# A change to a kernel

A Trainium2 kernel in raw Bass. Each change is traced through the code before it is run; then its result is given, and at the end why.

## The inputs

From the reference program:

~~~python
D_MODEL = 1024
BATCH = 1
SEQ = 2048
DEPTH = 1
CHUNK = 64
Q_BLOCK = 128
N_MIXERS = 3
D_FF = 4 * D_MODEL
EPS = 1e-6
A_HEADS = 8
A_HEAD_DIM = D_MODEL // (2 * A_HEADS)
A_V_DIM = 2 * A_HEAD_DIM
POOL_WINDOWS = (2, 4, 8, 16)
POOL_GROUP = D_MODEL // len(POOL_WINDOWS)
C_HEADS = 8
C_HEAD_DIM = D_MODEL // C_HEADS
C_KV_HEADS = 2
IDX_HEADS = 8
IDX_DIM = 64
TOPK_MAX = 256
C_SPLIT_SIZES = (C_HEADS * C_HEAD_DIM, C_KV_HEADS * C_HEAD_DIM, C_KV_HEADS * C_HEAD_DIM,
                 IDX_HEADS * IDX_DIM, IDX_DIM, IDX_HEADS)
C_IN = sum(C_SPLIT_SIZES)
kernel_name = "hybrid_diffattn_pool_dsa_trunk"
_drawn_inputs = setup_inputs
def setup_inputs(seed: int = 0) -> dict:
    key = jax.random.key(seed)
    ks = jax.random.split(key, 24)
    f32 = jnp.float32
    nA, nB, nC = _n_layers_of(0), _n_layers_of(1), _n_layers_of(2)
    def w(k, shape, fan_in, gain=1.0):
        return jax.random.normal(k, shape, f32) * (gain * fan_in ** -0.5)
    def g(k, shape):
        return 1.0 + 0.02 * jax.random.normal(k, shape, f32)
    def lam(k, shape):
        return 0.1 * jax.random.normal(k, shape, f32)
    return {
        "x": jax.random.normal(ks[0], (BATCH, SEQ, D_MODEL), f32),
        "norm1_g": g(ks[1], (DEPTH, D_MODEL)),
        "norm2_g": g(ks[2], (DEPTH, D_MODEL)),
        "a_w_in": w(ks[3], (nA, D_MODEL, 3 * D_MODEL), D_MODEL),
        "a_q_norm_g": g(ks[4], (nA, A_HEAD_DIM)),
        "a_k_norm_g": g(ks[5], (nA, A_HEAD_DIM)),
        "a_lambda_q1": lam(ks[6], (nA, A_HEAD_DIM)),
        "a_lambda_k1": lam(ks[7], (nA, A_HEAD_DIM)),
        "a_lambda_q2": lam(ks[8], (nA, A_HEAD_DIM)),
        "a_lambda_k2": lam(ks[9], (nA, A_HEAD_DIM)),
        "a_subln_g": g(ks[10], (nA, A_V_DIM)),
        "a_w_out": w(ks[11], (nA, A_HEADS * A_V_DIM, D_MODEL), A_HEADS * A_V_DIM, 0.5),
        "b_w_group": w(ks[12], (nB, len(POOL_WINDOWS), POOL_GROUP, POOL_GROUP), POOL_GROUP),
        "b_scale": g(ks[13], (nB, D_MODEL)),
        "c_w_in": w(ks[14], (nC, D_MODEL, C_IN), D_MODEL),
        "c_q_norm_g": g(ks[15], (nC, C_HEAD_DIM)),
        "c_k_norm_g": g(ks[16], (nC, C_HEAD_DIM)),
        "c_w_out": w(ks[17], (nC, C_HEADS * C_HEAD_DIM, D_MODEL), C_HEADS * C_HEAD_DIM, 0.5),
        "mlp_w1": w(ks[18], (DEPTH, D_MODEL, D_FF), D_MODEL),
        "mlp_w2": w(ks[19], (DEPTH, D_FF, D_MODEL), D_FF, 0.5),
    }
def setup_inputs(seed=0):
    import zlib
    import numpy as np
    out = dict(_drawn_inputs(seed))
    spreads = {}
    factors = {'norm1_g': 3.651,
     'norm2_g': 4.854,
     'a_q_norm_g': 7.743,
     'a_k_norm_g': 6.673,
     'a_lambda_q1': 5.427,
     'a_lambda_k2': 8.0,
     'a_subln_g': 6.43}
    for name, (base, spread) in spreads.items():
        noise = np.random.default_rng([zlib.crc32(name.encode()), seed]).standard_normal(out[name].shape)
        drawn = base * np.exp(spread * noise) if base else spread * noise
        out[name] = __import__('jax').numpy.asarray(drawn.astype(out[name].dtype))
    for name, factor in factors.items():
        out[name] = (out[name] * factor).astype(out[name].dtype)
    return out
~~~

## The kernel

This version passes the check below. Parts that the changes do not touch are left out, as marked.

~~~python
from contextlib import ExitStack
import concourse.bass as bass
from concourse import mybir
F32 = mybir.dt.float32
F32R = mybir.dt.float32r
BF16 = mybir.dt.bfloat16
ACT = mybir.ActivationFunctionType
ALU = mybir.AluOpType
AX = mybir.AxisListType
P = 128
S, D, DFF = 2048, 1024, 4096
H, DH = 8, 64
HD = 2 * DH
NT = S // P
KT = D // P
HALF = KT // 2
BANK = 512
TPB = BANK // P
# ... lines 19 to 30 left out
def late_banks(j):
    return bank_order(j)[len(early_banks(j)):]
# ... lines 33 to 44 left out
FIRST, MIDDLE, LAST, END = "first", "middle", "last", "end"
def turn_order(kind):
    order = []
    for j in range({END: 1}.get(kind, NT)):
        qk = [("qk", j - 1)] if kind in ((FIRST, MIDDLE) if j else (MIDDLE, LAST)) else []
        p = [("p", j - 1, n) for n in range(banks_of_tile(j - 1))] if kind != FIRST or j else []
        order += p[:1] + qk + p[1:] if j else qk + p
    return order
# ... lines 53 to 57 left out
def attention_steps(nc, x, norm1_g, w_in, q_g, k_g, lambdas, w_out, o_dram, u_t, w_out_raw, w_out_hi, w_out_lo):
    with ExitStack() as ctx:
# ... lines 60 to 71 left out
        k_hi = sb("k_hi", [P, 2, S], F32R)
        k_lo = sb("k_lo", [P, 2, S], F32R)
# ... lines 74 to 89 left out
        g_k = sb("g_k", [P, 1])
# ... lines 91 to 117 left out
        turn = ps("turn", [P, 2, BANK])
# ... lines 119 to 134 left out
        q_hi_set, k_hi_set, q_lo_set, k_lo_set = (
            sem("q_hi_set"), sem("k_hi_set"), sem("q_lo_set"), sem("k_lo_set"))
# ... lines 137 to 161 left out
        def act_split_weights(act, hp, pieces=range(4)):
            if positive(hp):
                act.wait_ge(proj_half, hp * 2 * NT)
            for n in pieces:
                act.wait_ge(w_loaded[n % 2], (hp * 2 + n // 2 + 1) * 48)
                act.activation(w_piece(w_hi, n), raw_piece(n), ACT.Copy).then_inc(w_hi_set, 1)
        def low_weights(engine, hp, n):
            engine.wait_ge(w_hi_set, hp * 4 + n + 1)
            engine.tensor_tensor(w_piece(w_lo, n), raw_piece(n), w_piece(w_hi, n).bitcast(F32), ALU.subtract)\
                .then_inc(w_lo_set[n % 2], 1)
        def act_split_u(act, hp, j, half):
# ... lines 173 to 176 left out
            act.activation(u_hi[:, kts, :], u_t[:, t, kts, :], ACT.Copy).then_inc(u_hi_set, 1)
        def pool_split_u(pool, hp, j, half):
# ... lines 179 to 181 left out
            pool.tensor_tensor(u_lo[:, kts, :], u_t[:, t, kts, :], u_hi[:, kts, :].bitcast(F32), ALU.subtract)\
                .then_inc(u_lo_set, 1)
        def pe_project(pe, hp, j, half):
            n = hp * NT + j
            if half == 0 and positive(n):
                pe.wait_ge(qkv_kept, n)
            if j == 0:
                for slot in range(2):
                    pe.wait_ge(w_lo_set[slot], hp * 2 + 1 + half)
            pe.wait_ge(u_lo_set, 2 * n + half + 1)
            for kt in range(half * HALF, (half + 1) * HALF):
                for a, w in ((u_hi, w_hi), (u_hi, w_lo), (u_lo, w_hi)):
                    last = pe.matmul(proj[:, 0:3 * HD], a[:, kt, :], w[:, kt, :],
                                     start=(kt == 0 and a is u_hi and w is w_hi),
                                     stop=(kt == KT - 1 and a is u_lo))
            last.then_inc(proj_half, 1)
        def act_keep_qkv(act, hp, j):
# ... lines 199 to 203 left out
            act.activation(qkv[:, j % 2, :], proj[:, 0:3 * HD], ACT.Copy).then_inc(qkv_kept, 1)
        def act_square_qk(act, hp, j):
            n = hp * NT + j
            act.wait_ge(qkv_kept, n + 1)
            if positive(n):
                act.wait_ge(qk_summed, n)
            act.activation(qk_sq[:, :], qkv[:, j % 2, 0:2 * HD], ACT.Square, scale=DH ** -0.5)\
               .then_inc(qk_squared, 1)
        def act_v(act, hp, j):
            t = NT - 1 - j % NT
            if not (isinstance(hp, int) and hp == 0):
                act.wait_ge(pv_done, (hp - 1) * GROUPS + group_index(j, banks_of_tile(j)))
            act.activation(v_s[:, t, 0:HD], qkv[:, j % 2, 2 * HD:3 * HD], ACT.Copy).then_inc(v_hi_set, 1)
        def low_v(engine, hp, j):
            t, n = NT - 1 - j % NT, hp * NT + j
            engine.wait_ge(v_hi_set, n + 1)
            engine.tensor_tensor(v_s[:, t, HD:2 * HD], qkv[:, j % 2, 2 * HD:3 * HD],
                                 v_s[:, t, 0:HD].bitcast(F32), ALU.subtract).then_inc(v_lo_set, 1)
        def dve_sum_qk(dve, hp, j):
            n = hp * NT + j
            dve.wait_ge(qk_squared, n + 1)
            if positive(n):
                dve.wait_ge(qk_var_set, n)
            dve.tensor_reduce(qk_ss[:, :], qk_sq[:, :].rearrange("p (g d) -> p g d", g=4), AX.X, ALU.add)\
               .then_inc(qk_summed, 1)
        def pool_project(pool, hp, j):
            n = hp * NT + j
            pool.wait_ge(qk_summed, n + 1)
            if positive(n):
                pool.wait_ge(qk_rs_set, n)
            pool.tensor_tensor(qk_var[:, :], qk_ss[:, :], eps[:, :], ALU.add).then_inc(qk_var_set, 1)
            pool.wait_ge(qk_var_set, n + 1)
            if positive(n):
                pool.wait_ge(qk_normed, n)
            pool.tensor_tensor(qk_rs[:, :], qk_var[:, :], minus_half[:, :], ALU.pow).then_inc(qk_rs_set, 1)
        def norm_qk(engine, hp, j):
            n = hp * NT + j
            engine.wait_ge(qk_rs_set, n + 1)
            if positive(n):
                engine.wait_ge(qk_turned, n)
            engine.tensor_tensor(
                qk_nat[:, :, :, :],
                qkv[:, j % 2, 0:2 * HD].rearrange("p (g d) -> p g d", g=4).unsqueeze(2)
                .to_broadcast([P, 4, 2, DH]),
                qk_rs[:, :].unsqueeze(2).unsqueeze(3).to_broadcast([P, 4, 2, DH]),
                ALU.mult).then_inc(qk_normed, 1)
        def pe_turn_qk(pe, hp, j, slot):
            n = hp * NT + j
            pe.wait_ge(qk_normed, n + 1)
            for g in range(4):
                last = pe.transpose(turn[:, slot, g * P:(g + 1) * P],
                                    qk_nat[:, g, :, :].rearrange("p a d -> p (a d)"), ident[:, :])
            last.then_inc(qk_turned, 1)
        def turned(slot, g, rows=slice(0, P)):
            return turn[rows, slot, g * 2 * P:(g + 1) * 2 * P].rearrange("p (m r) -> p m r", m=2)
        def act_turned_qk(act, hp, j, slot):
            t, n = NT - 1 - j % NT, hp * NT + j
            rows = slice(t * P, (t + 1) * P)
# ... lines 262 to 279 stand in the diff
                for j in range(2):
                    sp.dma_start(x_in[:, j, :], x[(NT - 1 - j) * P:(NT - j) * P, :]).then_inc(x_loaded[j], 16)
                sp.dma_start(g1_row, norm1_g.to_broadcast([P, D])).then_inc(g1_loaded, 16)
                load_weights(sp, 0, (0, 1))
                with nc.allow_non_contiguous_dma("gains and lambdas, once"):
                    for half in range(2):
                        sp.dma_start(g_q_raw[half * DH:(half + 1) * DH, :], q_g.rearrange("a d -> d a"))\
                          .then_inc(consts_loaded, 16)
                        sp.dma_start(g_k[half * DH:(half + 1) * DH, :], k_g.rearrange("a d -> d a"))\
                          .then_inc(consts_loaded, 16)
                    for n, v in enumerate(lambdas):
                        sp.dma_start(lam_v[:, n, :], v.to_broadcast([P, DH])).then_inc(consts_loaded, 16)
                load_weights(sp, 0, (2, 3))
                for j in range(2, NT):
                    sp.wait_ge(u_normed, j - 1)
                    sp.dma_start(x_in[:, j % 2, :], x[(NT - 1 - j) * P:(NT - j) * P, :])\
                      .then_inc(x_loaded[j % 2], 16)
            @block.gpsimd
            def _(pool):
                pool.memset(ident[:, :], 0.0).then_inc(ident_set, 1)
                pool.wait_ge(ident_set, 1)
                pool.affine_select(out=ident[:, :], in_=ident[:, :], compare_op=ALU.not_equal, fill=1.0,
                                   base=0, pattern=[[-1, P]], channel_multiplier=1).then_inc(ident_set, 1)
                pool.memset(minus_half[:, :], -0.5).then_inc(ident_set, 1)
                pool.memset(eps[:, :], EPS).then_inc(ident_set, 1)
                def x_factor(j):
                    pool.wait_ge(x_squared, j + 1)
                    pool.tensor_tensor(x_var[:, j % 2:j % 2 + 1], x_ss[:, j % 2:j % 2 + 1], eps[:, 0:1], ALU.add)\
                        .then_inc(x_var_set, 1)
                    pool.wait_ge(x_var_set, j + 1)
                    if j >= 2:
                        pool.wait_ge(u_normed, j - 1)
                    pool.tensor_tensor(x_rs[:, j % 2:j % 2 + 1], x_var[:, j % 2:j % 2 + 1],
                                       minus_half[:, 0:1], ALU.pow).then_inc(x_rs_set, 1)
                pool.wait_ge(ident_set, 4)
                x_factor(0)
                x_factor(1)
                low_weights(pool, 0, 0)
                for half in range(2):
                    pool_split_u(pool, 0, 0, half)
                low_weights(pool, 0, 2)
                for j in range(NT):
                    if j + 2 < NT:
                        x_factor(j + 2)
                    if j + 1 < NT:
                        for half in range(2):
                            pool_split_u(pool, 0, j + 1, half)
                    pool_project(pool, 0, j)
            @block.scalar
            def _(act):
                def x_square(j):
                    act.wait_ge(x_loaded[j % 2], 16 * (j // 2 + 1))
                    if j >= 1:
                        act.wait_ge(x_squared, j)
                    if j >= 2:
                        act.wait_ge(x_var_set, j - 1)
                    act.activation(x_junk, x_in[:, j % 2, :], ACT.Square, scale=D ** -0.5,
# ... lines 337 to 361 left out
            def _(dve):
                def u_norm(j):
                    dve.wait_ge(x_rs_set, j + 1)
                    if j >= 2:
                        dve.wait_ge(u_turned, j - 1)
                    dve.scalar_tensor_tensor(u_nat[:, j % 2, :], x_in[:, j % 2, :], x_rs[:, j % 2:j % 2 + 1],
                                             g1_row, ALU.mult, ALU.mult).then_inc(u_normed, 1)
                def u_keep(j):
                    dve.wait_ge(u_turned, j + 1)
                    dve.tensor_copy(u_t[:, NT - 1 - j, :, :].rearrange("p a b -> p (a b)"),
                                    scores[:, 2 * (j % 2):2 * (j % 2) + 2, :].rearrange("p a b -> p (a b)"))\
                       .then_inc(u_kept, 1)
                for par in range(2):
                    dve.memset(o_sum[:, par, :], 0.0).then_inc(o_stored[par], 16)
                dve.wait_ge(g1_loaded, 16)
                u_norm(0)
                u_norm(1)
                u_keep(0)
                low_weights(dve, 0, 1)
                dve.memset(mask_l[:, :], 0.0).then_inc(consts_set, 1)
                dve.memset(mask_r[:, :], 0.0).then_inc(consts_set, 1)
                dve.wait_ge(consts_set, 2)
                dve.memset(mask_l[0:1, 0:DH], 1.0).then_inc(consts_set, 1)
                dve.memset(mask_r[0:1, :], MASKED).then_inc(consts_set, 1)
                dve.wait_ge(consts_loaded, 16 * 8)
                dve.tensor_tensor(lam_w[:, :, :], lam_v[:, 0::2, :], lam_v[:, 1::2, :], ALU.mult)\
                   .then_inc(consts_set, 1)
                dve.tensor_scalar(g_q[:, :], g_q_raw[:, :], SCALE, None, ALU.mult).then_inc(consts_set, 1)
                dve.wait_ge(consts_set, 6)
                dve.tensor_reduce(lam_s[:, :], lam_w[:, :, :], AX.X, ALU.add).then_inc(lam_step, 1)
                dve.wait_ge(lam_step, 2)
                dve.tensor_tensor(lam_d[:, :], lam_e[:, 1:2], lam_e[:, 0:1], ALU.subtract).then_inc(lam_step, 1)
                dve.wait_ge(lam_step, 3)
                dve.tensor_scalar(neg_lam[:, :], lam_d[:, :], LAMBDA_INIT, None, ALU.subtract)\
                   .then_inc(lam_step, 1)
                low_weights(dve, 0, 3)
                for j in range(NT):
                    if j + 1 < NT:
                        u_keep(j + 1)
                    if j:
                        norm_qk(dve, 0, j - 1)
                    if j + 2 < NT:
                        u_norm(j + 2)
                    if j:
                        dve_turned_qk(dve, 0, j - 1, (j - 1) % 2)
                    dve_sum_qk(dve, 0, j)
                    low_v(dve, 0, j)
                norm_qk(dve, 0, NT - 1)
                dve_turned_qk(dve, 0, NT - 1, (NT - 1) % 2)
            @block.tensor
            def _(pe):
                def turn_u(j):
                    pe.wait_ge(u_normed, j + 1)
                    if j >= 2:
                        pe.wait_ge(u_kept, j - 1)
                    for kt in range(KT):
                        last = pe.transpose(scores[:, 2 * (j % 2) + kt // TPB, (kt % TPB) * P:(kt % TPB + 1) * P],
                                            u_nat[:, j % 2, kt * P:(kt + 1) * P], ident[:, :])
# ... lines 420 to 426 stand in the diff
                for j in range(NT):
                    if j + 1 < NT:
                        turn_u(j + 1)
                    for half in range(2):
                        pe_project(pe, 0, j, half)
                    if j:
                        turn_qk(j - 1)
                turn_qk(NT - 1)
        fills = {kind: turn_order(kind) for kind in (FIRST, MIDDLE, LAST, END)}
        assert all(len(fills[kind]) % 2 == 0 for kind in (FIRST, MIDDLE)) and NT % 2 == 0
        fills[END] = ([None] if len(fills[LAST]) % 2 else []) + fills[END]
        def slot_of(kind, what):
            return fills[kind].index(what) % 2
        def wait_slot(pe, h, kind, what):
            at, order = fills[kind].index(what), fills[kind]
            if at < 2 and kind == FIRST:
                return
            if at < 2:
                order = [(w[0], w[1] - NT) + w[2:] for w in fills[LAST if kind == END else MIDDLE][-2:]]
                if kind == END and None in fills[END]:
                    at -= 1
                last = order[at]
            else:
                last = order[at - 2]
# ... lines 451 to 457 stand in the diff
                n = bank_order(j).index(bank)
                if m == 1:
                    pe.wait_ge(exp_done, h * SCORED + score_index(j, 0, n) + 1)
                elif j:
                    before = bank_order(j - 1).index(bank)
# ... lines 463 to 468 stand in the diff
                masked = bank == banks_of(j) - 1
                if masked:
                    pe.matmul(scores[:, bank, width - DH:width], mask_l[:, :], mask_r[:, :],
                              start=True, stop=False, skip_group_check=True)
                pe.matmul(scores[:, bank, 0:width], q, k_hi[:, m, keys], start=not masked, stop=False,
                          skip_group_check=True)
                last = pe.matmul(scores[:, bank, 0:width], q, k_lo[:, m, keys], start=False, stop=True,
                                 skip_group_check=True)
                last.then_inc(scored, 1)
        def dve_max(dve, h, j, m, banks):
            par = j % 2
            for bank in banks:
                n = bank_order(j).index(bank)
                dve.wait_ge(scored, h * SCORED + score_index(j, m, n) + 1)
                dve.tensor_reduce(mx[:, par, m, n:n + 1], scores[:, bank, 0:bank_width(j, bank)], AX.X, ALU.max)\
                   .then_inc(bank_max, 1)
        def dve_bias(dve, h, j, m):
            par, nb = j % 2, banks_of(j)
            dve.wait_ge(bank_max, h * SCORED + score_index(j, m, nb))
            dve.tensor_reduce(bias[:, par, m:m + 1], mx[:, par, m, 0:nb], AX.X, ALU.max, negate=True)\
               .then_inc(bias_set, 1)
        def act_exps(act, h, j, m, banks):
            par = j % 2
            if banks[0] == banks_of(j) - 1:
                act.wait_ge(bias_set, h * 2 * NT + 2 * j + m + 1)
                if m == 0 and positive(h * GROUPS + group_index(j - 1, 0)):
                    act.wait_ge(p_turned, h * GROUPS + group_index(j - 1, 0))
                if m == 1 and positive(h * GROUPS + groups_before(j)):
                    act.wait_ge(combined, h * GROUPS + groups_before(j))
            for bank in banks:
                n, width = bank_order(j).index(bank), bank_width(j, bank)
                dst = (p_all[:, par, :] if m == 0 else p1)[:, bank * BANK:bank * BANK + width]
                act.activation(dst, scores[:, bank, 0:width], ACT.Exp, bias=bias[:, par, m:m + 1],
                               accum_out=z_part[:, par, m, n:n + 1]).then_inc(exp_done, 1)
        def group_columns(j, n):
            bank = bank_order(j % NT)[n]
            return slice(bank * BANK, bank * BANK + bank_width(j % NT, bank))
        def dve_coefficient(dve, h, j):
            par, nb = j % 2, banks_of_tile(j)
            dve.wait_ge(exp_done, h * SCORED + 2 * group_index(j, nb))
            dve.tensor_reduce(z[:, par, :], z_part[:, par, :, 0:nb], AX.X, ALU.add).then_inc(z_summed, 1)
            dve.wait_ge(z_summed, h * NT + j + 1)
            dve.reciprocal(rz[:, par, :], z[:, par, :]).then_inc(z_inverted, 1)
            dve.wait_ge(z_inverted, h * NT + j + 1)
            dve.tensor_scalar(neg_c[:, par:par + 1], z[:, par, 0:1], rz[:, par, 1:2], neg_lam[:, :],
                              ALU.mult, ALU.mult).then_inc(c_set, 1)
        def dve_combine(dve, h, j):
            par = j % 2
            dve.wait_ge(c_set, h * NT + j + 1)
            for bank in bank_order(j % NT):
                cols = slice(bank * BANK, bank * BANK + bank_width(j % NT, bank))
                dve.scalar_tensor_tensor(p_all[:, par, cols], p1[:, cols], neg_c[:, par:par + 1],
                                         p_all[:, par, cols], ALU.mult, ALU.add).then_inc(combined, 1)
        def pe_turn_p(pe, h, kind, j, n):
            bank = bank_order(j % NT)[n]
            pe.wait_ge(combined, h * GROUPS + group_index(j, n) + 1)
            wait_slot(pe, h, kind, ("p", j, n))
            slot = slot_of(kind, ("p", j, n))
            for c in range(bank_width(j % NT, bank) // P):
                at = bank * BANK + c * P
                last = pe.transpose(turn[:, slot, c * P:(c + 1) * P], p_all[:, j % 2, at:at + P], ident[:, :])
            last.then_inc(p_turned, 1)
        def act_turned_p(act, h, kind, j, n):
# ... lines 532 to 536 left out
            act.activation(pt_hi[:, g % 2, 0:width], turn[:, slot_of(kind, ("p", j, n)), 0:width], ACT.Copy)\
               .then_inc(pt_hi_set, 1)
        def dve_turned_p(dve, h, kind, j, n):
# ... lines 540 to 542 left out
            dve.tensor_tensor(pt_lo[:, g % 2, 0:width], turn[:, slot_of(kind, ("p", j, n)), 0:width],
                              pt_hi[:, g % 2, 0:width].bitcast(F32), ALU.subtract).then_inc(pt_lo_set, 1)
        def pe_values(pe, h, j, n):
# ... lines 546 to 552 left out
            for c in range(tiles):
# ... lines 554 to 556 left out
                last = pe.matmul(o_acc[:, 0:HD], pt_lo[:, g % 2, c * P:(c + 1) * P], v[:, 0:HD], start=False,
                                 stop=(n == nb - 1 and c == tiles - 1), skip_group_check=True)
            last.then_inc(pv_done, 1)
        def act_output_low(act, h, j):
            par, a = j % 2, h * NT + j
            act.wait_ge(pv_done, h * GROUPS + group_index(j, banks_of_tile(j)))
            act.wait_ge(z_inverted, a + 1)
            act.activation(o_tmp[:, par, :], o_acc[:, HD:2 * HD], ACT.Copy, scale=rz[:, par, 0:1])\
               .then_inc(o_low_set, 1)
        def dve_output(dve, h, j):
            par, a = j % 2, h * NT + j
            dve.wait_ge(o_low_set, a + 1)
            dve.wait_ge(o_stored[par], 16 * (h * (NT // 2) + j // 2 + 1))
            dve.scalar_tensor_tensor(o_sum[:, par, :], o_acc[:, 0:HD], rz[:, par, 0:1], o_tmp[:, par, :],
                                     ALU.mult, ALU.add).then_inc(o_summed, 1)
        def act_square_output(act, h, j):
            par, a = j % 2, h * NT + j
            act.wait_ge(o_summed, a + 1)
            act.activation(o_tmp[:, par, :], o_sum[:, par, :], ACT.Square, scale=HD ** -0.5,
                           accum_out=o_ss[:, par:par + 1])\
               .then_inc(o_squared, 1)
        def pool_output(pool, h, j):
            par, a = j % 2, h * NT + j
            pool.wait_ge(o_squared, a + 1)
            pool.tensor_tensor(o_var[:, par:par + 1], o_ss[:, par:par + 1], eps[:, 0:1], ALU.add)\
                .then_inc(o_var_set, 1)
            pool.wait_ge(o_var_set, a + 1)
            pool.tensor_tensor(o_rs[:, par:par + 1], o_var[:, par:par + 1], minus_half[:, 0:1], ALU.pow)\
                .then_inc(o_rs_set, 1)
        def act_norm_output(act, h, j):
            par, a = j % 2, h * NT + j
            act.wait_ge(o_rs_set, a + 1)
            act.activation(o_sum[:, par, :], o_sum[:, par, :], ACT.Copy, scale=o_rs[:, par:par + 1])\
               .then_inc(o_normed, 1)
        def store_outputs(sp, h, tiles):
            cols = bass.ds(h * HD if isinstance(h, int) else sp.snap(h * HD), HD)
            for j in tiles:
                t = NT - 1 - j
                sp.wait_ge(o_normed, h * NT + j + 1)
                sp.dma_start(o_dram[t * P:(t + 1) * P, cols], o_sum[:, j % 2, :])\
                  .then_inc(o_stored[j % 2], 16)
        def run_heads(engine, head):
            head(0, FIRST)
            with engine.Fori(1, H - 1) as h:
                head(h, MIDDLE)
            head(H - 1, LAST)
            head(H, END)
        def steps(kind):
            for j in range(2 if kind == END else NT):
                scoring, projecting = kind != END, kind in (FIRST, MIDDLE)
                yield (j, scoring, projecting,
                       projecting if j else kind in (MIDDLE, LAST),
                       kind != FIRST if j == 0 else kind != END,
                       kind != FIRST or j >= 2)
        def pe_head(pe, h, kind):
            for j, scoring, projecting, projected, one_back, two_back in steps(kind):
                order = bank_order(j)
                def turn_qk():
                    wait_slot(pe, h, kind, ("qk", j - 1))
                    pe_turn_qk(pe, h + 1, j - 1, slot_of(kind, ("qk", j - 1)))
                if scoring:
                    pe_scores(pe, h, j, 0, late_banks(j) if j else order[:-1])
                if two_back:
                    pe_values(pe, h, j - 2, banks_of_tile(j - 2) - 1)
                if projected and j == 0:
                    turn_qk()
                if scoring and j == 0:
                    pe_scores(pe, h, j, 0, order[-1:])
                if projecting:
                    pe_project(pe, h + 1, j, 0)
                if one_back:
                    pe_turn_p(pe, h, kind, j - 1, 0)
                if scoring:
                    pe_scores(pe, h, j, 1, order)
                if projected and j:
                    turn_qk()
                if projecting:
                    pe_project(pe, h + 1, j, 1)
                if one_back:
                    for n in range(1, banks_of_tile(j - 1)):
                        pe_turn_p(pe, h, kind, j - 1, n)
                        if scoring and n >= 2:
                            pe_scores(pe, h, j + 1, 0, early_banks(j + 1)[n - 2:n - 1])
                        pe_values(pe, h, j - 1, n - 1)
        def act_head(act, h, kind):
            for j, scoring, projecting, projected, one_back, two_back in steps(kind):
                nb = banks_of_tile(j - 1)
                order = bank_order(j)
                if projecting and j == 0:
                    act_split_weights(act, h + 1, (0, 1))
                if two_back:
                    act_output_low(act, h, j - 2)
                if projecting and j == 0:
                    for half in range(2):
                        act_split_u(act, h + 1, 0, half)
                if projected and j == 0:
                    act_turned_qk(act, h + 1, j - 1, slot_of(kind, ("qk", j - 1)))
                if projecting and j == 0:
                    act_split_weights(act, h + 1, (2,))
                if scoring:
                    act_exps(act, h, j, 0, order)
                if projecting and j == 0:
                    act_split_weights(act, h + 1, (3,))
                if one_back:
                    act_turned_p(act, h, kind, j - 1, 0)
                if two_back:
                    act_square_output(act, h, j - 2)
                if two_back and (kind in (FIRST, MIDDLE) or (kind == LAST and j < 2)):
                    act_v(act, h + 1, j - 2)
                if projecting and j < NT - 1:
                    act_split_u(act, h + 1, j + 1, 0)
                if projected and j:
                    act_turned_qk(act, h + 1, j - 1, slot_of(kind, ("qk", j - 1)))
                if two_back:
                    act_norm_output(act, h, j - 2)
                if scoring:
                    act_exps(act, h, j, 1, order[:2])
                if projecting and j and nb <= 2:
                    act_keep_qkv(act, h + 1, j)
                    act_square_qk(act, h + 1, j)
                if one_back and nb > 1:
                    act_turned_p(act, h, kind, j - 1, 1)
                if scoring and order[2:]:
                    act_exps(act, h, j, 1, order[2:])
                if one_back and nb > 2:
                    act_turned_p(act, h, kind, j - 1, 2)
                if projecting and (j == 0 or nb > 2):
                    act_keep_qkv(act, h + 1, j)
                    act_square_qk(act, h + 1, j)
                if projecting and j < NT - 1:
                    act_split_u(act, h + 1, j + 1, 1)
                if one_back and nb > 3:
                    act_turned_p(act, h, kind, j - 1, 3)
                if kind == LAST and j >= NT - KT:
                    act.wait_ge(w_out_loaded, 16 * KT)
                    act.activation(w_out_hi[:, j - (NT - KT), :], w_out_raw[:, j - (NT - KT), :],
                                   ACT.Copy).then_inc(w_out_hi_set, 1)
        def dve_head(dve, h, kind):
            for j, scoring, projecting, projected, one_back, two_back in steps(kind):
                nb = banks_of_tile(j - 1)
# ... lines 697 to 710 stand in the diff
                    if nb > 3:
                        dve_coefficient(dve, h, j - 1)
                    dve_combine(dve, h, j - 1)
                if two_back:
                    dve_output(dve, h, j - 2)
                if projected and j == 0:
                    dve_turned_qk(dve, h + 1, j - 1, slot_of(kind, ("qk", j - 1)))
                if scoring and j == 0:
                    dve_max(dve, h, j, 0, order[-1:])
                    dve_bias(dve, h, j, 0)
                if one_back and j == 0:
                    dve_combine(dve, h, j - 1)
                if projecting and j == 0:
                    low_weights(dve, h + 1, 3)
                if projected and j and not pool_norms(j - 1):
                    norm_qk(dve, h + 1, j - 1)
                if one_back and nb <= 2:
                    dve_turned_p(dve, h, kind, j - 1, 0)
                if scoring:
                    dve_max(dve, h, j, 1, order)
                    dve_bias(dve, h, j, 1)
                if one_back and nb > 2:
                    dve_turned_p(dve, h, kind, j - 1, 0)
                if projected and j:
                    dve_turned_qk(dve, h + 1, j - 1, slot_of(kind, ("qk", j - 1)))
                if projecting and j and nb <= 2:
                    dve_sum_qk(dve, h + 1, j)
                for n in range(1, min(nb, 3)):
                    if one_back:
                        dve_turned_p(dve, h, kind, j - 1, n)
                    if scoring:
                        dve_max(dve, h, j + 1, 0, early_banks(j + 1)[n - 1:n])
                if projecting and nb > 2:
                    dve_sum_qk(dve, h + 1, j)
                if one_back and nb > 3:
                    dve_turned_p(dve, h, kind, j - 1, 3)
        def pool_head(pool, h, kind):
            for j, scoring, projecting, projected, one_back, two_back in steps(kind):
                if projecting and j == 0:
                    low_weights(pool, h + 1, 0)
                    for half in range(2):
                        pool_split_u(pool, h + 1, 0, half)
                    low_weights(pool, h + 1, 2)
                if two_back:
                    pool_output(pool, h, j - 2)
                if two_back and (kind in (FIRST, MIDDLE) or (kind == LAST and j < 2)):
                    low_v(pool, h + 1, j - 2)
                if projecting and j < NT - 1:
                    pool_split_u(pool, h + 1, j + 1, 0)
                if projecting and j == 0:
                    pool_split_u(pool, h + 1, 1, 1)
                if projecting:
                    pool_project(pool, h + 1, j)
                    if pool_norms(j):
                        norm_qk(pool, h + 1, j)
                    if 0 < j < NT - 1:
                        pool_split_u(pool, h + 1, j + 1, 1)
                if kind == LAST and j >= NT - KT:
                    kt = j - (NT - KT)
                    pool.wait_ge(w_out_hi_set, kt + 1)
                    pool.tensor_tensor(w_out_lo[:, kt, :], w_out_raw[:, kt, :],
                                       w_out_hi[:, kt, :].bitcast(F32), ALU.subtract).then_inc(w_out_lo_set, 1)
# ... lines 773 to 807 left out
def output_step(nc, x, o_dram, sub_g, norm2_g, h_dram, u2_dram, w_hi, w_lo, u4,
                w1, w1_raw, w1_loaded):
    with ExitStack() as ctx:
# ... lines 811 to 831 left out
        o_turn = ctx.enter_context(nc.psum_tensor("o_turn", [P, D], F32))
        u_turn = ctx.enter_context(nc.psum_tensor("u_turn", [P, D], F32))
        product = ctx.enter_context(nc.psum_tensor("product", [P, 2, D], F32))
# ... lines 835 to 845 left out
        LAST = NT // 2 - 1
# ... lines 847 to 865 left out
        with nc.Block() as block:
            @block.sync
            def _(sp):
                def rows(r, q):
# ... lines 870 to 884 left out
                def tile(r, q):
                    ats = {"this": rows(r, q), "next": rows(r + 1, q)}
# ... lines 887 to 894 left out
                load(0, 0, rows(0, 0))
                load(0, 1, rows(0, 1))
# ... lines 897 to 923 left out
            def _(act):
                def split_o(r, q):
# ... lines 926 to 929 left out
                    act.activation(ot_hi[:, q, :], o_turn[:, :], ACT.Copy, scale=g_o[:, :]).then_inc(ot_hi_set, 1)
                def split_u(r, q):
# ... lines 932 to 934 left out
                    act.activation(split_target(u_hi, 0, r, q), u_turn[:, :], ACT.Copy).then_inc(u_hi_set, 1)
                def tile(r, q):
# ... lines 937 to 945 left out
                    act.activation(u_nat[:, q, :], h_out[:, q, :], ACT.Square, scale=D ** -0.5,
# ... lines 947 to 949 left out
                act.activation(g_o[:, :], g_raw[:, :], ACT.Copy, scale=1.0 - LAMBDA_INIT).then_inc(g_set, 1)
# ... lines 951 to 955 left out
            def _(dve):
                def split_o(r, q):
                    n = r * 2 + q
                    dve.wait_ge(ot_hi_set, n + 1)
                    dve.scalar_tensor_tensor(ot_lo[:, q, :], o_turn[:, :], g_o[:, :], ot_hi[:, q, :].bitcast(F32),
                                             ALU.mult, ALU.subtract).then_inc(ot_lo_set, 1)
                def norm_u(r, q):
                    n = r * 2 + q
                    dve.wait_ge(h_rs_set, n + 1)
                    dve.scalar_tensor_tensor(u_nat[:, q, :], h_out[:, q, :], h_rs[:, q:q + 1], g2_row[:, :],
                                             ALU.mult, ALU.mult).then_inc(u_normed, 1)
                def split_u(r, q):
                    dve.wait_ge(u_hi_set, r * 2 + q + 1)
                    dve.tensor_tensor(split_target(u_lo, 1, r, q), u_turn[:, :],
                                      split_target(u_hi, 0, r, q).bitcast(F32), ALU.subtract)\
# ... lines 971 to 992 left out
            def _(pe):
                def turn_o(r, q):
# ... lines 995 to 997 left out
                    for kt in range(KT):
                        last = pe.transpose(o_turn[:, kt * P:(kt + 1) * P], o_in[:, q, kt * P:(kt + 1) * P],
                                            ident[:, :])
                    last.then_inc(o_turned, 1)
                def turn_u(r, q):
# ... lines 1003 to 1005 left out
                    for kt in range(KT):
                        last = pe.transpose(u_turn[:, kt * P:(kt + 1) * P], u_nat[:, q, kt * P:(kt + 1) * P],
                                            ident[:, :])
                    last.then_inc(u_turned, 1)
                def half(r, q, dh):
# ... lines 1011 to 1015 left out
                    for kt in range(KT):
                        for a, w in ((ot_hi, w_hi), (ot_hi, w_lo), (ot_lo, w_hi)):
                            last = pe.matmul(product[:, q, cols], a[:, q, kt * P:(kt + 1) * P], w[:, kt, cols],
                                             start=(kt == 0 and a is ot_hi and w is w_hi),
                                             stop=(kt == KT - 1 and a is ot_lo))
                    last.then_inc(multiplied, 1)
# ... lines 1022 to 1032 left out
def mlp_step(nc, h_dram, u2_dram, w1, w2, out, y, hid_hi, hid_lo, u4, w1_raw, w1_loaded):
    with ExitStack() as ctx:
# ... lines 1035 to 1052 left out
        banks = ctx.enter_context(nc.psum_tensor("banks", [P, 8, BANK], F32))
# ... lines 1054 to 1072 left out
        with nc.Block() as block:
# ... lines 1074 to 1094 left out
            def _(pool):
                def split_w1(it, n):
                    pool.wait_ge(w1_hi_set, it * W1N + n + 1)
                    pool.tensor_tensor(w1_lo[:, n % 2, :, :], w1_raw[:, n % 2, :, :],
                                       w1_hi[:, n % 2, :, :].bitcast(F32), ALU.subtract).then_inc(w1_lo_set, 1)
                def body(b, it, chunk):
                    split_w1(it, 0)
                    split_w1(it, 1)
                    for j in range(FT):
                        for n in range(NH):
                            pool.wait_ge(hid_hi_set, it * E + j * NH + n + 1)
                            rows = slice(n * BANK, (n + 1) * BANK)
                            pool.tensor_tensor(hid_lo[:, j, rows], relu_sq[:, n, :],
                                               hid_hi[:, j, rows].bitcast(F32), ALU.subtract)\
# ... lines 1109 to 1113 left out
            def _(act):
# ... lines 1115 to 1126 left out
                def split_w1(it, n):
# ... lines 1128 to 1132 left out
                    act.activation(w1_hi[:, n % 2, :, :], w1_raw[:, n % 2, :, :], ACT.Copy).then_inc(w1_hi_set, 1)
                def body(b, it, chunk):
# ... lines 1135 to 1144 left out
                    for j in range(FT):
                        for n in range(NH):
# ... lines 1147 to 1151 left out
                            act.activation(hid_hi[:, j, n * BANK:(n + 1) * BANK], relu_sq[:, n, :], ACT.Copy)\
# ... lines 1153 to 1156 left out
                        act.activation(w2_hi[:, j // 2, (j % 2) * 2:(j % 2) * 2 + 2, :], w2_raw[:, j % 2, :, :],
                                       ACT.Copy).then_inc(w2_hi_set, 1)
# ... lines 1159 to 1162 left out
            def _(dve):
                def body(b, it, chunk):
                    for j in range(FT):
                        for n in range(NH):
# ... lines 1167 to 1172 left out
                            dve.scalar_tensor_tensor(relu_sq[:, n, :], banks[:, j * NH + n, :], 0.0, relu[:, n, :],
                                                     ALU.max, ALU.mult).then_inc(sq_set, 1)
                        dve.wait_ge(w2_hi_set, it * W2N + j + 1)
                        piece = (slice(None), j // 2, slice((j % 2) * 2, (j % 2) * 2 + 2))
                        dve.tensor_tensor(w2_lo[piece], w2_raw[:, j % 2, :, :], w2_hi[piece].bitcast(F32),
                                          ALU.subtract).then_inc(w2_lo_set, 1)
# ... lines 1179 to 1189 left out
            def _(pe):
                def body(b, it, chunk):
                    for j in range(FT):
                        pe.wait_ge(w1_lo_set, it * W1N + j + 1)
                        for n in range(NH):
# ... lines 1195 to 1199 left out
                            for kt in range(KT):
                                for w, u in ((w1_hi, u_hi), (w1_hi, u_lo), (w1_lo, u_hi)):
                                    last = pe.matmul(banks[:, e, :], w[:, j % 2, kt, :],
# ... lines 1203 to 1205 left out
                            last.then_inc(hid_done, 1)
                    for g in range(G):
# ... lines 1208 to 1216 left out
                        for j in range(FT):
                            for a, w in ((hid_hi, w2_hi), (hid_hi, w2_lo), (hid_lo, w2_hi)):
                                last = pe.matmul(banks[:, g % 8, :], a[:, j, t * P:(t + 1) * P], w[:, dh, j, :],
                                                 start=(j == 0 and a is hid_hi and w is w2_hi),
                                                 stop=(j == FT - 1 and a is hid_lo))
                        last.then_inc(y_done, 1)
# ... lines 1223 to 1264 left out
~~~

## The check

Each version is built for the chip and then run in the instruction-level simulator with its race detector on. The run must end, and the outputs must be finite and agree with the reference within bounds. A version can fail by a data race, a semaphore race, a deadlock, NaN or inf, wrong values, a read of memory that it has not written, or a refusal by the build. The simulator fills memory that was never written with NaN and refuses most reads of bytes that still belong to an earlier tile.

## Change 1, to the kernel above

~~~diff
--- before.py
+++ after.py
@@ -262,18 +262,18 @@
             act.wait_ge(qk_turned, n + 1)
             if not (isinstance(hp, int) and hp == 0):
                 act.wait_ge(scored, (hp - 1) * SCORED + 2 * group_index(j, banks_of_tile(j)))
+            act.activation(k_hi[:, :, rows], turned(slot, 1), ACT.Copy, scale=g_k[:, :]).then_inc(k_hi_set, 1)
             act.activation(q_s[:, :, rows], turned(slot, 0), ACT.Copy, scale=g_q[:, :]).then_inc(q_hi_set, 1)
-            act.activation(k_hi[:, :, rows], turned(slot, 1), ACT.Copy, scale=g_k[:, :]).then_inc(k_hi_set, 1)
         def dve_turned_qk(dve, hp, j, slot):
             t, n = NT - 1 - j % NT, hp * NT + j
             rows, low = slice(t * P, (t + 1) * P), slice(DH, P)
-            dve.wait_ge(k_hi_set, n + 1)
+            dve.wait_ge(q_hi_set, n + 1)
+            dve.scalar_tensor_tensor(k_lo[:, :, rows], turned(slot, 1), g_k[:, :],
+                                     k_hi[:, :, rows].bitcast(F32), ALU.mult, ALU.subtract)\
+               .then_inc(k_lo_set, 1)
             dve.scalar_tensor_tensor(q_s[low, :, rows], turned(slot, 0, low), g_q[low, :],
                                      q_s[low, :, rows].bitcast(F32), ALU.mult, ALU.subtract)\
                .then_inc(q_lo_set, 1)
-            dve.scalar_tensor_tensor(k_lo[:, :, rows], turned(slot, 1), g_k[:, :],
-                                     k_hi[:, :, rows].bitcast(F32), ALU.mult, ALU.subtract)\
-               .then_inc(k_lo_set, 1)
         with nc.Block() as block:
             @block.sync
             def _(sp):
@@ -420,7 +420,7 @@
                     last.then_inc(u_turned, 1)
                 def turn_qk(j):
                     if j >= 2:
-                        pe.wait_ge(k_lo_set, j - 1)
+                        pe.wait_ge(q_lo_set, j - 1)
                     pe_turn_qk(pe, 0, j, j % 2)
                 pe.wait_ge(ident_set, 4)
                 turn_u(0)
@@ -451,7 +451,7 @@
             if last[0] == "p":
                 pe.wait_ge(pt_lo_set, h * GROUPS + group_index(last[1], last[2]) + 1)
             else:
-                pe.wait_ge(k_lo_set, (h + 1) * NT + last[1] + 1)
+                pe.wait_ge(q_lo_set, (h + 1) * NT + last[1] + 1)
         def pe_scores(pe, h, j, m, banks):
             t = NT - 1 - j
             for bank in banks:
@@ -463,6 +463,8 @@
                     pe.wait_ge(exp_done, h * SCORED + score_index(j - 1, 1, before) + 1)
                 else:
                     pe.wait_ge(k_lo_set, h * NT + NT - TPB * bank)
+                    if n == 0:
+                        pe.wait_ge(q_lo_set, h * NT + 1)
                 width = bank_width(j, bank)
                 q = q_s[:, m, t * P:(t + 1) * P]
                 keys = slice(bank * BANK, bank * BANK + width)
@@ -697,14 +699,17 @@
                 order = bank_order(j)
                 if one_back and nb <= 3:
                     dve_coefficient(dve, h, j - 1)
-                if scoring:
-                    dve_max(dve, h, j, 0, late_banks(j) if j else order[:-1])
-                    if j:
-                        dve_bias(dve, h, j, 0)
+                if scoring and j:
+                    dve_max(dve, h, j, 0, late_banks(j))
+                    dve_bias(dve, h, j, 0)
+                if scoring and j == 0:
+                    dve_max(dve, h, j, 0, order[:2])
                 if j == 1 and projecting:
                     dve_sum_qk(dve, h + 1, 0)
                 if projected and j == 0:
                     norm_qk(dve, h + 1, j - 1)
+                if scoring and j == 0:
+                    dve_max(dve, h, j, 0, order[2:-1])
                 if projecting and j == 0:
                     low_weights(dve, h + 1, 1)
                 if one_back and j:
~~~

### Trace

1. The hunks, in the diff's order.
- Hunk 1a, `act_turned_qk`: the ScalarE copy into `k_hi` (increments `k_hi_set`) now comes before the copy into `q_s` (increments `q_hi_set`). Both read `turn[:, slot]`.
- Hunk 1b, `dve_turned_qk`: the wait moves from `k_hi_set` to `q_hi_set`; the `k_lo` op (`k_lo_set`) now comes before the `q_s[low]` op (`q_lo_set`).
- Hunk 2, prologue `turn_qk`: TensorE waits on `q_lo_set >= j - 1` instead of `k_lo_set`.
- Hunk 3, `wait_slot`: the "qk" case waits on `q_lo_set` instead of `k_lo_set`.
- Hunk 4, `pe_scores`: for m == 0, j == 0, n == 0, a new wait `q_lo_set >= h * NT + 1`.
- Hunk 5, `dve_head`: at j == 0 the `dve_max` over `order[:-1]` is split into `order[:2]` before `norm_qk` and `order[2:-1]` after it.

2. Build. No new buffer, shape or operand. All four semaphores are declared at `sem("q_hi_set"), sem("k_hi_set"), sem("q_lo_set"), sem("k_lo_set")`. Each is still incremented once per tile n = hp·16 + j, so the counts keep their meaning.

3. Hunk 1, VectorE after ScalarE. Does the `k_lo` op see `k_hi`? It reads `k_hi[:, :, rows]` after `dve.wait_ge(q_hi_set, n + 1)`. That increment is attached to the second activation. The Trainium skill, "PSUM — Partial Sum Buffer", states that the ScalarE and VectorE queues are strict FIFO and that an increment attached to an engine instruction fires at its completion. The change mirrors the old form, where the wait was on the last activation. The wait on the last one also keeps VectorE off the `turn` bank while ScalarE reads it. The `q_s[low]` read is covered directly by `q_hi_set`.

4. Hunks 2 and 3, reuse of a `turn` slot. The last reader of slot j % 2 is now the `q_lo` op. Prologue j = 2 waits `q_lo_set >= 1` (tile 0, slot 0); j = 15 waits `>= 14` (tile 13, slot 1). In `wait_slot`, ("qk", −1) for head h gives (h+1)·16 − 1 + 1 = (h+1)·16, the tile n = (h+1)·16 − 1. Both waits follow the reordering correctly. With `at < 2 and kind == FIRST` there is no wait; that follows the block boundary and is unchanged.

5. Hunk 4, which tile do the scores at j = 0 read? `t = NT - 1 - j` = 15, so `q = q_s[:, m, 15·128:16·128]`. That is written by tile n = 16h, whose `q_lo` op raises `q_lo_set` to 16h + 1. The new wait names exactly that value, at n == 0, the first bank issued. Later banks and m = 1 sit behind it on the TensorE queue. Can it block for ever? Tile 16h is turned in head h − 1, step j = 1, long before. Closed for j = 0.

6. Keys at j = 0. `k_lo_set >= 16h + 16 − 4·bank`: bank 3 needs 16h + 4 (t = 15..12), bank 0 needs 16h + 16 (t = 0). `k_lo_set` is still incremented by the op that writes `k_lo`, and that op waited on `q_hi_set`, which follows `k_hi`. Keys remain covered.

7. Queries at j ≥ 1. The old code covered them through `k_lo_set >= 16h + 16`, since `k_lo` was the last op of the last tile. Now that value covers the `q_lo` ops of tiles 16h .. 16h + 14 by VectorE order, since each precedes the `k_lo` op of tile 16h + 15. It does not cover the `q_lo` op of tile 16h + 15, which writes `q_s[low, :, 0:128]` and is read at j = 15. Early banks of j + 1 = 1 are issued at step 0 after `pe_scores(pe, h, j, 0, order[-1:])`, so they sit behind all bank waits. Is tile 16h + 15 covered by another line?

8. Slot order for MIDDLE and LAST. `turn_order` at j = 0 gives `qk + p`: position 0 is ("qk", −1), positions 1.. are ("p", −1, n). At j = 1, `p[:1] + qk + p[1:]` follows. `banks_of_tile` is left out; tile −1 is j % NT = 15. If it has one bank, position 2 is ("p", 0, 0); otherwise it is ("p", −1, 1). Either way position 2 has `last = order[0]` = ("qk", −1). Two cases of h arise. `pe_turn_p(pe, h, ...)` calls `wait_slot(pe, h, ...)` with the scoring head h, giving `q_lo_set >= (h+1)·16 − 1 + 1` = (h+1)·16. The turn itself is `pe_turn_qk(pe, h + 1, j - 1, ...)`, n = (h+1)·16 − 1.

9. This corrects the indexing of steps 5 to 7. The tile turned at j = 0 of head h is n = 16h + 15 only if `hp·NT + j` = (h+1)·16 − 1 = 16h + 15, which holds. So the last tile of head h is turned in head h's own step 0, and `q_lo_set >= (h+1)·16` = 16h + 16 is exactly its `q_lo` op. TensorE passes that wait at step 0 or step 1, well before the read at j = 15. For FIRST (h = 0) all 16 tiles finish in the earlier `nc.Block()`. The gap of step 7 is closed by hunk 3.

10. Writes into `q_s` and `k_hi` for head h + 1. `act.wait_ge(scored, (hp - 1) * SCORED + 2 * group_index(j, banks_of_tile(j)))` stands before both activations, so swapping them leaves the write-after-read cover intact. The VectorE writes to `k_lo` come after `q_hi_set`, so they inherit it.

11. Hunk 5, coverage of banks. `order[:2]`, `order[2:-1]` and the later `order[-1:]` cover every bank once provided `order` has at least 3 entries. At j = 0, t = 15 attends 2048 keys, four banks of 512, matching the `16 − 4·bank` wait. `bank_order` is left out. The increments of `bank_max` stay in order n = 0, 1, 2, 3, and `dve_bias` still waits for all four.

12. Hunk 5, deadlock. VectorE at j = 0: max n = 0, 1; `norm_qk` tile 16h + 15; max n = 2; then `dve_turned_qk`; then max n = 3. TensorE issues `order[:-1]` first, then `pe_values`, then `turn_qk` (waits `qk_normed`), then the last bank (waits `k_lo_set`). Max n = 2 needs only the third score, issued before `turn_qk`. `norm_qk` waits `qk_rs_set` and `qk_turned >= n`, both from head h − 1's step 15. Moving it earlier removes a dependency of `qk_normed` on the third score. No cycle forms.

13. Neighbours of the moved `norm_qk`. It writes `qk_nat` under `qk_turned >= n` and reads `qkv` and `qk_rs` under `qk_rs_set >= n + 1`. `dve_max` touches `scores` and `mx` only. The two share no bytes. Overwrite of `qkv[:, j % 2]` is guarded in left-out lines; an earlier read only helps there.

14. Waited values. Every new wait on `q_hi_set` and `q_lo_set` is met by increments of one engine in one order, so one increment meets each value.

15. Forecast. No certain fault was found. The riskiest access is TensorE's read of `q_s[low, :, 0:128]` at j = 15, which lost its cover by `k_lo_set`. It is closed by `pe.wait_ge(q_lo_set, (h + 1) * NT + last[1] + 1)` in `wait_slot`, and the j = 0 read by the new `q_lo_set >= h * NT + 1`. The version is expected to pass.

Verdict before the run: it passes the check (chance of passing: 88 in 100).

### Result

The version passed the check.

## Why change 1 passed

A near version failed with a data race:

~~~text
PsumBankConflict: PSUM bank conflict (core 0): DVE READ(turn) and the earlier Activation READ(turn) both use PSUM bank 4, partitions 0-31, and nothing orders them: the earlier instruction is Activation instruction #19 and engine DVE is only synchronized with Activation instructions through #18.
Prior Instruction I-405 : ACT Activation out=[dt.float32r@q_s_set+1920:[[4096, 128], [2048, 2], [1, 128]]] in=[dt.float32@turn_set:[[1024, 128], [1, 256]], 0, dt.float32@g_q_set:[[1, 128], [1, 1]], 0] func=ActivationFunctionType.Copy  update:S[q_hi_set]++1
[cut]
~~~

From that version to this one:

~~~diff
--- before.py
+++ after.py
@@ -268,9 +268,8 @@
             t, n = NT - 1 - j % NT, hp * NT + j
             rows, low = slice(t * P, (t + 1) * P), slice(DH, P)
-            dve.wait_ge(k_hi_set, n + 1)
+            dve.wait_ge(q_hi_set, n + 1)
             dve.scalar_tensor_tensor(k_lo[:, :, rows], turned(slot, 1), g_k[:, :],
                                      k_hi[:, :, rows].bitcast(F32), ALU.mult, ALU.subtract)\
                .then_inc(k_lo_set, 1)
-            dve.wait_ge(q_hi_set, n + 1)
             dve.scalar_tensor_tensor(q_s[low, :, rows], turned(slot, 0, low), g_q[low, :],
                                      q_s[low, :, rows].bitcast(F32), ALU.mult, ALU.subtract)\
@@ -624,8 +623,8 @@
                 if projected and j == 0:
                     turn_qk()
+                if scoring and j == 0:
+                    pe_scores(pe, h, j, 0, order[-1:])
                 if projecting:
                     pe_project(pe, h + 1, j, 0)
-                if scoring and j == 0:
-                    pe_scores(pe, h, j, 0, order[-1:])
                 if one_back:
                     pe_turn_p(pe, h, kind, j - 1, 0)
~~~

The tightest place is the first VectorE read of `turn` in `dve_turned_qk`. `turned(slot, 0)` and `turned(slot, 1)` are two 256-column halves of one 512-column slot, so they share one PSUM bank. The Trainium skill, "PSUM — Partial Sum Buffer", states that two engines on one bank and quadrant collide even when both read, and even on disjoint columns. The change makes the `q_s` copy ScalarE's last read of the slot, and `dve.wait_ge(q_hi_set, n + 1)` stands before both VectorE ops.

The near version kept `dve.wait_ge(k_hi_set, n + 1)` before the `k_lo` op and waited on `q_hi_set` only before the `q_s[low]` op. The data in `k_hi` was ordered, but the bank was not. The message names I-405, the copy into `q_s` with `S[q_hi_set]++1`, as Activation instruction #19, with DVE synchronized only through #18, likely the `k_hi` copy. The DVE instruction is cut, but the message gives partitions 0-31. The `q_s[low]` op reads only partitions 64 to 127, so of the two reads in `dve_turned_qk` it can only be the `k_lo` op. The diff's other lines move one `pe_scores` call on TensorE, which does not touch `turn`. Message and skill agree.

In the original kernel the same `k_hi_set` wait was safe because the `k_hi` copy came last. The other cover, `q_lo_set` in `turn_qk`, `wait_slot` and `pe_scores`, has no failing run (not run). The pass settles nothing about the chip.

The trace in hindsight. Step 3 decided it: the wait on the last activation "keeps VectorE off the `turn` bank while ScalarE reads it", the exact conflict of the near version. One sentence of step 7 is false, without effect on the forecast: no early bank of j = 1 is issued at step 0. `one_back` is false there for FIRST, and `late_banks` does not depend on the kind, so `early_banks(1)` must be empty or those banks would never be scored. Steps 8 and 9 recount: ("qk", −1) gives (h+1)·16 = 16h + 16, the `q_lo` op of tile 16h + 15. Step 9 says that it corrects the indexing of steps 5 to 7, but their indices were already right. Steps 8, 11 and 13 rested on left-out lines (`banks_of_tile`, `bank_order`, the guard on `qkv`); the pass settles those doubts for the simulator, along with the cycle question of step 12. Step 15 ranked the `q_s[low]` read at j = 15 as riskiest; the one failure on record is the bank conflict of step 3.

To carry over. When two ScalarE reads of one PSUM bank and quadrant are reordered, check that the first VectorE access there is ordered after whichever ScalarE read is now last, not only after the one whose output it consumes. Disjoint columns and read against read do not exempt the pair.
